# A change to a kernel

A Trainium2 kernel in Tile. Each change is traced through the code before it is run; then its result is given, and at the end why.

## The inputs

From the reference program:

~~~python
D_MODEL = 1024
BATCH = 1
SEQ = 256
DEPTH = 2
CONV_WIDTH = 512
CONV_A_K = 3
N_HEADS = 8
HEAD_DIM = 64
ATTN_WIDTH = N_HEADS * HEAD_DIM
ROT_DIM = HEAD_DIM // 4
ROPE_THETA = 500000.0
MOBA_BLOCK = 256
MOBA_TOPK = 3
Q_CHUNK = 64
LRU_WIDTH = 512
LRU_BLOCKS = 8
LRU_BLOCK_DIM = LRU_WIDTH // LRU_BLOCKS
CONV_C_K = 4
LRU_C = 8.0
N_BRANCHES = 3
IN_COLS = 3 * CONV_WIDTH + 3 * ATTN_WIDTH + 2 * LRU_WIDTH + N_BRANCHES * D_MODEL
D_FF = 2816
N_EXPERTS = 8
TOP_K = 2
EXPERT_FF = 3584
EPS = 1e-6
NEG = -1e30
kernel_name = "hybrid_gated_conv_moba_rglru_moe"
_drawn_inputs = setup_inputs
def setup_inputs(seed: int = 0) -> dict:
    key = jax.random.key(seed)
    ks = iter(jax.random.split(key, 32))
    L = DEPTH
    n_dense = (DEPTH + 1) // 2
    n_moe = DEPTH // 2
    def nrm(shape, fan_in):
        return jax.random.normal(next(ks), shape, jnp.float32) * (fan_in ** -0.5)
    def gain(shape):
        return 1.0 + 0.02 * jax.random.normal(next(ks), shape, jnp.float32)
    def bias(shape):
        return 0.02 * jax.random.normal(next(ks), shape, jnp.float32)
    a0 = jax.random.uniform(next(ks), (L, LRU_WIDTH), jnp.float32, 0.9, 0.999)
    return {
        "x": jax.random.normal(next(ks), (BATCH, SEQ, D_MODEL), jnp.float32),
        "norm_mix": gain((L, D_MODEL)),
        "w_in": nrm((L, D_MODEL, IN_COLS), D_MODEL),
        "conv_a_w": nrm((L, CONV_A_K, CONV_WIDTH), CONV_A_K),
        "wo_a": nrm((L, CONV_WIDTH, D_MODEL), CONV_WIDTH),
        "q_norm": gain((L, HEAD_DIM)),
        "k_norm": gain((L, HEAD_DIM)),
        "wo_b": nrm((L, ATTN_WIDTH, D_MODEL), ATTN_WIDTH),
        "conv_c_w": nrm((L, CONV_C_K, LRU_WIDTH), CONV_C_K),
        "conv_c_b": bias((L, LRU_WIDTH)),
        "rg_w_r": nrm((L, LRU_BLOCKS, LRU_BLOCK_DIM, LRU_BLOCK_DIM), LRU_BLOCK_DIM),
        "rg_b_r": bias((L, LRU_WIDTH)),
        "rg_w_i": nrm((L, LRU_BLOCKS, LRU_BLOCK_DIM, LRU_BLOCK_DIM), LRU_BLOCK_DIM),
        "rg_b_i": bias((L, LRU_WIDTH)),
        "rg_lambda": jnp.log(a0 / (1.0 - a0)),
        "wo_c": nrm((L, LRU_WIDTH, D_MODEL), LRU_WIDTH),
        "w_o": nrm((L, D_MODEL, D_MODEL), D_MODEL),
        "norm_ffn": gain((L, D_MODEL)),
        "ffn_w_gate": nrm((n_dense, D_MODEL, D_FF), D_MODEL),
        "ffn_w_up": nrm((n_dense, D_MODEL, D_FF), D_MODEL),
        "ffn_w_down": nrm((n_dense, D_FF, D_MODEL), D_FF),
        "moe_router": nrm((n_moe, D_MODEL, N_EXPERTS), D_MODEL),
        "moe_w_gate": nrm((n_moe, N_EXPERTS, D_MODEL, EXPERT_FF), D_MODEL),
        "moe_w_up": nrm((n_moe, N_EXPERTS, D_MODEL, EXPERT_FF), D_MODEL),
        "moe_w_down": nrm((n_moe, N_EXPERTS, EXPERT_FF, D_MODEL), EXPERT_FF),
    }
def setup_inputs(seed=0):
    import zlib
    import numpy as np
    out = dict(_drawn_inputs(seed))
    spreads = {}
    factors = {'q_norm': 4.356, 'k_norm': 6.474, 'rg_b_r': 8.0, 'rg_b_i': 6.767}
    for name, (base, spread) in spreads.items():
        noise = np.random.default_rng([zlib.crc32(name.encode()), seed]).standard_normal(out[name].shape)
        drawn = base * np.exp(spread * noise) if base else spread * noise
        out[name] = __import__('jax').numpy.asarray(drawn.astype(out[name].dtype))
    for name, factor in factors.items():
        out[name] = (out[name] * factor).astype(out[name].dtype)
    return out
~~~

## The kernel

This version passes the check below.

~~~python
from collections import deque
import numpy as np
import concourse.bass as bass
import concourse.tile as tile
from concourse import mybir
from concourse._compat import with_exitstack
F32 = mybir.dt.float32
FR = mybir.dt.float32r
I32 = mybir.dt.int32
AF = mybir.ActivationFunctionType
OP = mybir.AluOpType
AX = mybir.AxisListType
PSUM = bass.MemoryType.PSUM
P = 128
D = 1024
KT = 8
S = 256
L = 2
NH = 8
NE = 8
F1 = 2816
FT1 = F1 // P
F2 = 3584
NC2 = F2 // 512
EPS = 1e-6
CAP = 128
RAWS = 6
AHEAD = 2
RATE = 1.25
MRATE = 0.34
TURN = 5
K_ID, K_SUT, K_IOTA, K_MASK = 0, 128, 256, 384
K_COS = 640
K_SIN = 896
K_HSEL = 1152
K_TRI = 1154
K_N = 1218
Q_NM = 0
Q_NF = 16
Q_CA = 32
Q_CC = 56
Q_CB = 88
Q_BR = 96
Q_BI = 104
Q_LAM = 112
Q_QK = 120
Q_RT = 128
Q_N = 192
SWAP = list(range(8, 16)) + list(range(8)) + list(range(16, 32))
XA, BA, CA, QQ, KK, VV, XC, GC, GATE = range(9)
def _b(ap, pos, shape):
    return ap.unsqueeze(pos).to_broadcast(shape)
@with_exitstack
def trunk(ctx, tc, xt, cst, par, rgw, w_in, w_br, w_o, f_gu, f_d, m_g, m_u, m_d, out):
    nc = tc.nc
    dve, act, pe = nc.vector, nc.scalar, nc.tensor
    const = ctx.enter_context(tc.tile_pool(name="const", bufs=1))
    state = ctx.enter_context(tc.tile_pool(name="state", bufs=1))
    raws = ctx.enter_context(tc.tile_pool(name="raws", bufs=6))
    parts = ctx.enter_context(tc.tile_pool(name="parts", bufs=3))
    acts = ctx.enter_context(tc.tile_pool(name="acts", bufs=2))
    xs = [state.tile([P, 4, S], F32, tag=f"x{i}", name=f"x{i}") for i in range(2)]
    def xk(k):
        return xs[k // 4][:, k % 4]
    def x2(k):
        return xs[k // 4][:, k % 4:k % 4 + 2]
    par_t = const.tile([P, Q_N], F32, name="par_t")
    cst_t = const.tile([P, K_N], F32, name="cst_t")
    ones = const.tile([P, P], F32, name="ones")
    nc.gpsimd.memset(ones, 1.0)
    act.dma_start(par_t, par)
    for j in range(4):
        nc.sync.dma_start(x2(2 * j), xt[:, 2 * j:2 * j + 2])
    ident = cst_t[:, K_ID:K_ID + P]
    sut = cst_t[:, K_SUT:K_SUT + P]
    iota = cst_t[:, K_IOTA:K_IOTA + P]
    mask = cst_t[:, K_MASK:K_MASK + 256]
    cosT = cst_t[:, K_COS:K_COS + 256]
    sinT = cst_t[:, K_SIN:K_SIN + 256]
    hsel = cst_t[:, K_HSEL:K_HSEL + 2]
    tri = cst_t[:, K_TRI:K_TRI + 64].rearrange("p (a b) -> p a b", a=8)
    router = par_t[:, Q_RT:Q_RT + 64].rearrange("p (k e) -> p k e", k=KT)
    eps_t = const.tile([P, 1], F32, name="eps_t")
    dve.memset(eps_t, EPS)
    act.activation(const.tile([P, 1], F32, name="warm"), eps_t, AF.Square)
    sp2 = const.tile([P, 8], F32, name="sp2")
    sp4 = const.tile([P, 8], F32, name="sp4")
    hb = const.tile([P, 16], F32, name="hb")
    def softplus_consts():
        lam = par_t[:, Q_LAM:Q_LAM + 8]
        dve.tensor_scalar(hb, par_t[:, Q_BR:Q_BR + 16], 0.5, None, OP.mult)
        t = [const.tile([P, 8], F32, name=f"spt{i}") for i in range(5)]
        a, e, s, q, w = t
        dve.tensor_scalar(a, lam, -1.0, None, OP.mult)
        dve.tensor_tensor(a, a, lam, OP.max)
        act.activation(e, a, AF.Exp, scale=-1.0)
        dve.tensor_scalar(s, e, 2.0, None, OP.add)
        dve.reciprocal(s, s)
        dve.tensor_tensor(s, s, e, OP.mult)
        dve.tensor_tensor(q, s, s, OP.mult)
        dve.memset(w, 1.0 / 15)
        for n in (13, 11, 9, 7, 5, 3, 1):
            dve.tensor_tensor(w, w, q, OP.mult)
            dve.tensor_scalar(w, w, 1.0 / n, None, OP.add)
        dve.tensor_tensor(w, w, s, OP.mult)
        dve.tensor_scalar(a, lam, -1.0, 0.0, OP.mult, OP.max)
        dve.tensor_scalar(w, w, 2.0, None, OP.mult)
        dve.tensor_tensor(w, w, a, OP.add)
        dve.tensor_scalar(sp2, w, -2.0, None, OP.mult)
        dve.tensor_scalar(sp4, w, -4.0, None, OP.mult)
    U, H = 1024, 2048
    def load(raw, src, o, n, pieces=1):
        n = min(n - o, H)
        step = n // pieces
        for i in range(0, n, step):
            nc.sync.dma_start(raw[:, i:i + step], src[:, o + i:o + i + step])
        return raw
    def unit():
        return raws.tile([P, H], F32, tag="raw", name="raw")
    def tiles(src, n, new=unit, pieces=1):
        st = {}
        def get(i):
            o = i * U
            if o % H == 0:
                st["raw"] = load(new(), src, o, n, pieces)
            return split(st["raw"], o % H, min(U, n - o))
        return get
    def split(raw, o, n):
        hi = parts.tile([P, U], FR, tag="whi", name="whi")
        lo = parts.tile([P, U], FR, tag="wlo", name="wlo")
        r = raw[:, o:o + n]
        act.copy(hi[:, :n], r)
        dve.tensor_tensor(lo[:, :n], r, hi[:, :n].bitcast(F32), OP.subtract)
        return hi, lo
    def mm3(ps, wh, wl, at, xh, xl, first, last):
        n = len(xh)
        for k in range(n):
            w = wh[:, (at + k) * P:(at + k + 1) * P]
            pe.matmul(ps, w, xh[k], start=first and k == 0, stop=False)
            pe.matmul(ps, w, xl[k], start=False, stop=False)
        for k in range(n):
            pe.matmul(ps, wl[:, (at + k) * P:(at + k + 1) * P], xh[k], start=False, stop=last and k == n - 1)
    def split_act(hi, lo, src, scale=None):
        if scale is None:
            act.copy(hi, src)
            dve.tensor_tensor(lo, src, hi.bitcast(F32), OP.subtract)
        else:
            act.activation(hi, src, AF.Copy, scale=scale)
            dve.scalar_tensor_tensor(lo, src, scale, hi.bitcast(F32), OP.mult, OP.subtract)
    def two(shape, name):
        t = acts.tile([P, 2] + shape[1:], FR, tag="hx", name=name)
        return t[:, 0], t[:, 1]
    psums = []
    def bank(tag, bufs, name):
        return psums[-1].tile([P, 512], F32, tag=tag, bufs=bufs, name=name)
    def bank2(tag, bufs, name):
        return bank(tag, bufs, name).rearrange("p (a b) -> p a b", a=2)
    class Flow:
        def __init__(self):
            self.ahead = deque()
            self.queue = deque()
            self.lag = []
            self.rate, self.due = 1.0, 0.0
        def push(self, *fs):
            self.queue.extend(fs)
        def soon(self, *fs):
            self.lag.extend(fs)
        def settle(self):
            while self.lag:
                lag, self.lag = self.lag, []
                for f in lag:
                    f()
        def flush(self, n=None):
            while self.queue and (n is None or n > 0):
                self.queue.popleft()()
                n = None if n is None else n - 1
        def until(self, mark):
            while mark not in done:
                self.queue.popleft()()
        def step(self, prep, mm):
            self.ahead.append((prep(), mm))
            if len(self.ahead) > AHEAD:
                self.run()
        def run(self):
            w, mm = self.ahead.popleft()
            lag, self.lag = self.lag, []
            mm(w)
            for f in lag:
                f()
            self.due = min(self.due + self.rate, 3.0)
            self.flush(int(self.due))
            self.due -= int(self.due)
        def end(self):
            while self.ahead:
                self.run()
    flow = Flow()
    done = set()
    def blocks(src, nk, xs, evac, pieces=1, single=False):
        st = {}
        get = tiles(src, nk * 512, pieces=pieces)
        def mm(i):
            def f(w):
                xh, xl = ([x[:, k] for k in range(nk)] if not isinstance(x, list) else x for x in xs())
                hi, lo = w
                n = U // (nk * P)
                for b in range(n):
                    blk_ = i * n + b
                    if blk_ % 2 == 0 or single:
                        st["ps"] = bank2("mm", 3, "ps_mm")
                    mm3(st["ps"][:, blk_ % 2], hi, lo, b * nk, xh, xl, True, True)
                    if single:
                        evac(blk_, st["ps"][:, blk_ % 2])
                    elif blk_ % 2 == 1:
                        evac(blk_ // 2, st["ps"])
            return f
        for i in range(nk * 512 // U):
            flow.step(lambda i=i: get(i), mm(i))
    class Norm:
        def __init__(self, col):
            self.g = par_t[:, col:col + KT]
            self.xh, self.xl = two([P, KT, S], "xg")
            self.ps = bank("sm", 3, "ps_st")
        def pair(self, j):
            self.split(j)
            self.square(j)
            if j == 3:
                flow.soon(self.sums, self.finish)
        def split(self, j):
            for k in (2 * j, 2 * j + 1):
                split_act(self.xh[:, k], self.xl[:, k], xk(k), self.g[:, k:k + 1])
        def square(self, j):
            sq = acts.tile([P, 2, S], F32, tag="sq", bufs=2, name="sq")
            act.activation(sq, x2(2 * j), AF.Square)
            if j == 0:
                self.sq = sq
            else:
                dve.tensor_tensor(self.sq, self.sq, sq, OP.add)
        def sums(self):
            for b in range(2):
                pe.matmul(self.ps[:, :S], ones, self.sq[:, b], start=b == 0, stop=b == 1)
        def finish(self):
            rstd = acts.tile([P, S], F32, tag="rstd", name="rstd")
            act.activation(rstd, self.ps[:, :S], AF.Sqrt, bias=eps_t, scale=1.0 / D)
            dve.reciprocal(rstd, rstd)
            self.rstd, self._rb = rstd, _b(rstd, 1, [P, 2, S])
        @property
        def rb(self):
            return self._rb
        def raw_parts(self):
            return self.xh, self.xl
        def parts(self):
            return self.hh, self.hl
        def normed(self):
            def one(j):
                def f():
                    if j == 0:
                        self.hh, self.hl = two([P, KT, S], "xn")
                    t = acts.tile([P, 2, S], F32, tag="sq", bufs=2, name="xr")
                    dve.tensor_tensor(t, x2(2 * j), self.rb, OP.mult)
                    for b in range(2):
                        k = 2 * j + b
                        split_act(self.hh[:, k], self.hl[:, k], t[:, b], self.g[:, k:k + 1])
                return f
            return [one(j) for j in range(4)]
    class Norms:
        def __init__(self, col):
            self.col = col
        def pair(self, j):
            if j == 0:
                self.norm = Norm(self.col)
            self.norm.pair(j)
    def mixer(l, norm, mp):
        def t2(name, bufs=2, dt=F32):
            return mp.tile([P, 2, S], dt, tag=name, bufs=bufs, name=name)
        rg_t = mp.tile([P, 2, 4, P], F32, tag="rg", name="rg")
        flow.push(lambda: nc.sync.dma_start(rg_t, rgw[l]))
        late, lateA = [], []
        xcp = mp.tile([P, 4, S + 3], F32, tag="xcp", name="xcp")
        nc.gpsimd.memset(xcp[:, :, 0:3], 0.0)
        xcv = [t2("xcv") for _ in range(2)]
        gl = [t2("gl") for _ in range(2)]
        ccw = par_t[:, Q_CC + 16 * l:Q_CC + 16 * l + 16].rearrange("p (k b) -> p k b", k=4)
        ccb = par_t[:, Q_CB + 4 * l:Q_CB + 4 * l + 4]
        def ev_xc(j, ps):
            act.copy(xcp[:, 2 * j:2 * j + 2, 3:S + 3], ps)
            def conv():
                for b in range(2):
                    f = 2 * j + b
                    o = xcv[j][:, b]
                    act.activation(o, xcp[:, f, 3:S + 3], AF.Identity, bias=ccb[:, f:f + 1], scale=ccw[:, 3, f:f + 1])
                    for k in range(3):
                        dve.scalar_tensor_tensor(o, xcp[:, f, k:k + S], ccw[:, k, f:f + 1], o, OP.mult, OP.add)
            late.append(conv)
        def ev_gc(j, ps):
            g = gl[j]
            act.copy(g, ps)
            def gelu():
                w = t2("gt", 3)
                act.activation(w, g, AF.Square, scale=0.044715 ** 0.5)
                dve.scalar_tensor_tensor(w, w, 1.0, g, OP.add, OP.mult)
                act.activation(w, w, AF.Tanh, scale=0.7978845608028654)
                dve.scalar_tensor_tensor(g, w, 1.0, g, OP.add, OP.mult)
            late.append(gelu)
        co = {}
        def recur(j):
            st = {}
            def gates():
                z = [bank2("sm", 3, "ps_z") for _ in range(2)]
                tr, ti = t2("l1", 1), t2("l2", 1)
                for i, t in ((0, tr), (1, ti)):
                    for b in range(2):
                        pe.matmul(z[i][:, b], rg_t[:, i, 2 * j + b], xcv[j][:, b], start=True, stop=True)
                    for b in range(2):
                        c = 8 * i + 4 * l + 2 * j + b
                        act.activation(t[:, b], z[i][:, b], AF.Tanh, bias=hb[:, c:c + 1], scale=0.5)
                st.update(tr=tr, ti=ti)
            def decay():
                tr, ti = st["tr"], st["ti"]
                a, w = t2("l3", 1), t2("l4", 1)
                for b in range(2):
                    f = 4 * l + 2 * j + b
                    act.activation(a[:, b], tr[:, b], AF.Exp, bias=sp4[:, f:f + 1], scale=sp4[:, f:f + 1])
                    act.activation(tr[:, b], tr[:, b], AF.Tanh, bias=sp2[:, f:f + 1], scale=sp2[:, f:f + 1])
                dve.scalar_tensor_tensor(w, a, 1.0, tr, OP.add, OP.mult)
                dve.tensor_scalar(w, w, 0.0, None, OP.min)
                dve.tensor_scalar(a, w, 1.0, None, OP.add)
                dve.scalar_tensor_tensor(w, a, 1.0, w, OP.add, OP.mult)
                dve.scalar_tensor_tensor(ti, ti, 1.0, xcv[j], OP.add, OP.mult)
                act.activation(w, w, AF.Sqrt, scale=-1.0)
                st.update(a=a, w=w)
            def scan():
                a, w, ti, tr = st["a"], st["w"], st["ti"], st["tr"]
                dve.tensor_tensor(ti, ti, w, OP.mult)
                for b in range(2):
                    dve.tensor_tensor_scan(tr[:, b], a[:, b], ti[:, b], 0.0, op0=OP.mult, op1=OP.add)
                dve.scalar_tensor_tensor(ti, gl[j], 0.25, tr, OP.mult, OP.mult)
                if j == 0:
                    co["h"] = mp.tile([P, 4, S], FR, tag="brh", bufs=2, name="ch")
                    co["l"] = mp.tile([P, 4, S], FR, tag="brl", bufs=2, name="cl")
                split_act(co["h"][:, 2 * j:2 * j + 2], co["l"][:, 2 * j:2 * j + 2], ti)
                if j == 1:
                    done.add(f"c{l}")
            return [gates, decay, scan]
        cv = {}
        qk = [[None] * 2 for _ in range(2)]
        ps_st = bank("at", 2, "ps_q")
        ps_s = ps_st[:, 0:32].rearrange("p (i t h) -> p i t h", i=2, t=2)
        def ev_qk(i):
            gain = par_t[:, Q_QK + 4 * l + 2 * i:Q_QK + 4 * l + 2 * i + 2]
            def ev(j, ps):
                sh = t2("gt", 3)
                sq = t2("gt", 3)
                r = mp.tile([P, 2, S], F32, tag=f"qk{i}{j}", name=f"qk{i}{j}")
                act.activation(sq, ps, AF.Square)
                dve.stream_shuffle(sh, ps, SWAP)
                dve.scalar_tensor_tensor(r, ps, gain[:, 0:1], _b(cosT, 1, [P, 2, S]), OP.mult, OP.mult)
                def sums():
                    for b in range(2):
                        for tt in range(2):
                            f = 2 * j + b
                            pe.matmul(ps_s[:, i, tt, 2 * f:2 * f + 2], sq[:, b, tt * P:tt * P + P], hsel, start=True, stop=True)
                flow.soon(sums)
                dve.scalar_tensor_tensor(sh, sh, gain[:, 1:2], _b(sinT, 1, [P, 2, S]), OP.mult, OP.mult)
                dve.tensor_tensor(r, r, sh, OP.add)
                qk[i][j] = r
            return ev
        rqk = mp.tile([P, 2, 2, 8], F32, tag="rqk", name="rqk")
        rq = rqk[:, 0]
        def qk_stats():
            act.activation(rqk, ps_s, AF.Sqrt, bias=eps_t)
            dve.reciprocal(rqk, rqk)
            kx = mp.tile([P, 2, 8, 64], F32, tag="xcp", name="kx")
            for t in range(2):
                act.copy(kx[:, t], _b(rqk[:, 1, t], 2, [P, 8, 64]))
            cv["kx"] = kx
        def k_scale(j):
            def f():
                pk = bank2("sm", 3, "ps_k")
                for b in range(2):
                    f_ = 2 * j + b
                    for t in range(2):
                        w = cv["kx"][:, t, 2 * f_:2 * f_ + 2].rearrange("p h d -> p (h d)")
                        pe.matmul(pk[:, b, t * P:t * P + P], w, ident, start=True, stop=True)
                dve.tensor_tensor(qk[1][j], qk[1][j], pk, OP.mult)
            return f
        v = mp.tile([P, 2, 512], F32, tag="v", name="v")
        def values():
            st = {}
            get = tiles(w_in[l, VV], 4096)
            def mm(i):
                def f(w):
                    hi, lo = w
                    if i == 0:
                        st["ps"] = [bank("mm", 3, "ps_v") for _ in range(2)]
                    hh, hl = norm.raw_parts()
                    for t in range(2):
                        ts = slice(t * P, t * P + P)
                        for xs, w in ((hh, hi), (hl, hi), (hh, lo)):
                            for k in (2 * i, 2 * i + 1):
                                o = (k % 2) * 512
                                pe.matmul(st["ps"][t], xs[:, k, ts], w[:, o:o + 512], start=k == 0 and w is hi and xs is hh,
                                          stop=k == KT - 1 and w is lo)
                    if i == 3:
                        ps, rt = bank("sm", 3, "ps_t"), mp.tile([P, 2], F32, tag="rt", name="rt")
                        for t in range(2):
                            pe.matmul(ps[:, t:t + 1], norm.rstd[:, t * P:t * P + P], ident[:, 0:1], start=True, stop=True)
                        dve.tensor_copy(rt, ps[:, 0:2])
                        for t in range(2):
                            act.activation(v[:, t], st["ps"][t], AF.Copy, scale=rt[:, t:t + 1])
                return f
            for i in range(4):
                flow.step(lambda i=i: get(i), mm(i))
        def ev_xa(j, ps):
            if j == 0:
                cv["xa"] = [t2("xa") for _ in range(2)]
                cv["ua"] = mp.tile([P, 4, S + 2], F32, tag="ua", name="ua")
                nc.gpsimd.memset(cv["ua"][:, :, 0:2], 0.0)
                cv["ah"] = mp.tile([P, 4, S], FR, tag="brh", bufs=2, name="ah")
                cv["al"] = mp.tile([P, 4, S], FR, tag="brl", bufs=2, name="al")
            dve.tensor_tensor(cv["xa"][j], ps, norm.rb, OP.mult)
        caw = par_t[:, Q_CA + 12 * l:Q_CA + 12 * l + 12].rearrange("p (k b) -> p k b", k=3)
        def ev_ca(j, ps):
            ua, xa = cv["ua"], cv["xa"]
            dve.tensor_tensor(ua[:, 2 * j:2 * j + 2, 2:S + 2], xa[j], ps, OP.mult)
            def conv():
                for b in range(2):
                    f = 2 * j + b
                    o = xa[j][:, b]
                    act.activation(o, ua[:, f, 2:S + 2], AF.Copy, scale=caw[:, 2, f:f + 1])
                    for k in range(2):
                        dve.scalar_tensor_tensor(o, ua[:, f, k:k + S], caw[:, k, f:f + 1], o, OP.mult, OP.add)
            def out():
                dve.tensor_tensor(xa[j], xa[j], cv["ba", j], OP.mult)
                split_act(cv["ah"][:, 2 * j:2 * j + 2], cv["al"][:, 2 * j:2 * j + 2], xa[j])
                if j == 1:
                    done.add(f"a{l}")
            lateA.extend([conv, out])
        def ev_ba(j, ps):
            cv["ba", j] = t2(f"l{j + 1}", 1)
            dve.tensor_tensor(cv["ba", j], ps, norm.rb, OP.mult)
        bo = {}
        def pair(f):
            hv = [slice(64 * i, 64 * i + 64) for i in range(2)]
            spans = ((0, slice(0, 128)), (1, slice(128, 384)))
            st = {}
            def scores():
                pss = [bank("at", 2, "ps_s") for _ in range(2)]
                q, k = qk[0][f // 2][:, f % 2], qk[1][f // 2][:, f % 2]
                for i, ps in enumerate(pss):
                    pe.matmul(ps[:, 0:128], q[hv[i], 0:128], k[hv[i], 0:128], start=True, stop=True)
                for i, ps in enumerate(pss):
                    pe.matmul(ps[:, 128:384], q[hv[i], 128:256], k[hv[i]], start=True, stop=True)
                st["sm"] = []
                for i, ps in enumerate(pss):
                    h = 2 * f + i
                    sm = mp.tile([P, 384], F32, tag="sm", bufs=4, name="sm")
                    mx = mp.tile([P, 6], F32, tag="mx", bufs=4, name="mx")
                    for t, sl in spans:
                        dve.tensor_tensor_reduce(sm[:, sl], ps[:, sl], mask[:, 128:256] if t == 0 else mask, rq[:, t, h:h + 1], -3e38,
                                                 OP.add, OP.max, mx[:, t:t + 1])
                    dve.tensor_scalar(mx[:, 0:2], mx[:, 0:2], -0.125, None, OP.mult)
                    for t, sl in spans:
                        act.activation(sm[:, sl], sm[:, sl], AF.Exp, bias=mx[:, t:t + 1], scale=0.125,
                                       accum_out=mx[:, 2 + t:3 + t])
                    dve.reciprocal(mx[:, 4:6], mx[:, 2:4])
                    for t, sl in spans:
                        act.activation(sm[:, sl], sm[:, sl], AF.Copy, scale=mx[:, 4 + t:5 + t])
                    st["sm"].append(sm)
            def turn():
                st["pT"] = []
                for sm in st["sm"]:
                    pt = bank("sm", 3, "ps_pt")
                    for i in range(3):
                        pe.transpose(pt[:, i * P:i * P + P], sm[:, i * P:i * P + P], ident)
                    pT = mp.tile([P, 384], F32, tag="pT", bufs=2, name="pT")
                    act.copy(pT, pt[:, 0:384])
                    st["pT"].append(pT)
            def values():
                po = bank("sm", 3, "ps_o")
                hs = [slice((2 * f + i) * 64, (2 * f + i) * 64 + 64) for i in range(2)]
                for i, pT in enumerate(st["pT"]):
                    pe.matmul(po[hv[i], 0:256], v[:, 0, hs[i]], pT[:, 0:256], start=True, stop=False)
                for i, pT in enumerate(st["pT"]):
                    pe.matmul(po[hv[i], 128:256], v[:, 1, hs[i]], pT[:, 256:384], start=False, stop=True)
                if f == 0:
                    bo["h"] = mp.tile([P, 4, S], FR, tag="brh", bufs=2, name="bh")
                    bo["l"] = mp.tile([P, 4, S], FR, tag="brl", bufs=2, name="bl")
                split_act(bo["h"][:, f], bo["l"][:, f], po[:, 0:256])
                if f == 3:
                    done.add(f"b{l}")
            return scores, turn, values
        mg = mp.tile([P, KT, S], F32, tag="mg", name="mg")
        mo = {}
        def branch(i, n, ys, mark=None):
            sig = {}
            for hf in range(2):
                def ev_g(j, ps):
                    t = t2("gt", 3)
                    act.activation(t, ps, AF.Tanh, scale=0.5)
                    sig[j] = t
                def ev_y(j, ps, hf=hf):
                    q = 4 * hf + 2 * j
                    m = mg[:, q:q + 2]
                    if n == 0:
                        dve.scalar_tensor_tensor(m, sig[j], 1.0, ps, OP.add, OP.mult)
                    else:
                        dve.scalar_tensor_tensor(sig[j], sig[j], 1.0, ps, OP.add, OP.mult)
                        dve.tensor_tensor(m, m, sig[j], OP.add)
                    if n == 2:
                        if q == 0:
                            mo["h"], mo["l"] = two([P, KT, S], "mo")
                        split_act(mo["h"][:, q:q + 2], mo["l"][:, q:q + 2], m, 0.5)
                blocks(w_in[l, GATE + 2 * i + hf], KT, norm.parts, ev_g)
                if mark is not None:
                    flow.until(mark)
                blocks(w_br[l, i, hf], 4, ys, ev_y)
        flow.push(*norm.normed())
        blocks(w_in[l, XA], KT, norm.raw_parts, ev_xa, pieces=2 if l == 0 else 1)
        values()
        flow.push(*norm.normed())
        blocks(w_in[l, BA], KT, norm.raw_parts, ev_ba)
        blocks(w_in[l, QQ], KT, norm.parts, ev_qk(0))
        if l == 0:
            flow.push(softplus_consts)
        blocks(w_in[l, KK], KT, norm.parts, ev_qk(1))
        blocks(w_in[l, CA], KT, norm.parts, ev_ca)
        flow.push(qk_stats, k_scale(0), k_scale(1))
        hs = [pair(f) for f in range(4)]
        flow.push(hs[0][0], hs[1][0])
        flow.rate = RATE
        blocks(w_in[l, XC], KT, norm.parts, ev_xc)
        flow.push(*lateA)
        blocks(w_in[l, GC], KT, norm.parts, ev_gc)
        lq = deque([lambda i=i: late[i]() for i in range(4)] + recur(0) + recur(1))
        for f in range(4):
            flow.push(hs[f][1], lq.popleft(), hs[f][2])
            if f < 2:
                flow.push(hs[f + 2][0])
            flow.push(lq.popleft())
        flow.push(*lq)
        branch(0, 0, lambda: (cv["ah"], cv["al"]), f"a{l}")
        branch(1, 1, lambda: (bo["h"], bo["l"]), f"b{l}")
        flow.rate = 1.0
        branch(2, 2, lambda: (co["h"], co["l"]), f"c{l}")
        flow.end()
        return lambda: (mo["h"], mo["l"])
    def mix_out(l, ms, after, end=True):
        for hf in range(2):
            def ev_o(j, ps, hf=hf):
                q = 4 * hf + 2 * j
                dve.tensor_tensor(x2(q), x2(q), ps, OP.add)
                after(q // 2)
            def ev_1(b, ps, hf=hf):
                k = 4 * hf + b
                dve.tensor_tensor(xk(k), xk(k), ps, OP.add)
                if b % 2 == 1:
                    after(k // 2)
            blocks(w_o[l, hf], KT, ms, ev_o if end else ev_1, single=not end)
        if end:
            flow.end()
    def ffn(norm, after, fp):
        th = fp.tile([P, FT1, S], FR, name="th")
        tl = fp.tile([P, FT1, S], FR, name="tl")
        flow.push(*norm.normed())
        hold = {}
        def ev(c, late):
            def f(j, ps):
                if j == 0:
                    s = fp.tile([P, 2, S], F32, tag="s", bufs=2, name="s")
                    if not late:
                        dve.tensor_tensor(s, ps, norm.rb, OP.mult)
                        act.activation(s, s, AF.Silu)
                    else:
                        act.activation(s, ps, AF.Silu)
                    hold["s"] = s
                else:
                    s = hold["s"]
                    if not late:
                        dve.tensor_tensor(s, s, norm.rb, OP.mult)
                    dve.tensor_tensor(s, s, ps, OP.mult)
                    split_act(th[:, 2 * c:2 * c + 2], tl[:, 2 * c:2 * c + 2], s)
            return f
        for c in range(F1 // 256):
            late = c > 1
            blocks(f_gu[c], KT, norm.parts if late else norm.raw_parts, ev(c, late))
        for m in range(KT):
            st = {}
            get = tiles(f_d[m], FT1 * P)
            def mm(i, m=m, st=st):
                def f(w):
                    hi, lo = w
                    if i == 0:
                        st["ps"] = bank("mm", 3, "ps_d")
                    o, n = 8 * i, min(8, FT1 - 8 * i)
                    mm3(st["ps"][:, :S], hi, lo, 0, [th[:, o + k] for k in range(n)], [tl[:, o + k] for k in range(n)],
                        i == 0, i == 2)
                    if i == 2:
                        dve.tensor_tensor(xk(m), xk(m), st["ps"][:, :S], OP.add)
                        if m % 2 == 1:
                            after(m // 2)
                return f
            for i in range(3):
                flow.step(lambda i=i, get=get: get(i), mm(i))
        flow.end()
    class Moe:
        def __init__(self, ep):
            self.ep = ep
            self.n_raw = 0
            self.x = self.more = None
            self.g = par_t[:, Q_NF + 8:Q_NF + 16]
        def tile(self, shape, name, dt=F32, bufs=1, tag=None):
            return self.ep.tile(shape, dt, tag=tag or name, bufs=bufs, name=name)
        def pair(self, j):
            if j == 0:
                self.acc = self.tile([P, 2, D], "acc")
                self.h2h, self.h2l = two([P, 2, D], "h2")
                self.ps_l = [bank("sm", 3, "ps_l") for _ in range(2)]
                self.ps_v = [bank(t, b, "ps_v") for t, b in (("sm", 3), ("at", 2))]
                self.exact = acts.tile([P, 2, P], FR, tag="rstd", name="exact")
                act.copy(self.exact[:, 0], sut)
                act.copy(self.exact[:, 1], ones)
                self.gr = self.tile([P, KT, 8], "gr")
                dve.tensor_tensor(self.gr, router, _b(self.g, 2, [P, KT, 8]), OP.mult)
            sq = acts.tile([P, 2, S], F32, tag="sq", bufs=2, name="sq")
            if j == 2:
                self.warm = self.tile([P, 1], "warm")
                act.activation(self.warm, eps_t, AF.Sqrt)
            act.activation(sq, x2(2 * j), AF.Square)
            def sums():
                for t in range(2):
                    for k in (2 * j, 2 * j + 1):
                        pe.matmul(self.ps_l[t][:, 0:8], xk(k)[:, t * P:t * P + P], self.gr[:, k], start=k == 0, stop=k == KT - 1)
                if j == 3:
                    self.logits()
            def squares():
                for t in range(2):
                    for k in (2 * j, 2 * j + 1):
                        pe.matmul(self.ps_v[t][:, 0:1], sq[:, k % 2, t * P:t * P + P], ones[:, 0:1], start=k == 0, stop=k == KT - 1)
            def turn():
                ps = bank2(*(("mm", 3) if j < 3 else ("sm", 3)), "ps_tr")
                for t in range(2):
                    for b in range(2):
                        pe.transpose(ps[:, t, b * P:b * P + P], xk(2 * j + b)[:, t * P:t * P + P], ident)
                c = slice(256 * j, 256 * j + 256)
                act.copy(self.h2h[:, :, c], ps)
                act.copy(self.acc[:, :, c], ps)
                def low():
                    dve.tensor_tensor(self.h2l[:, :, c], self.acc[:, :, c], self.h2h[:, :, c].bitcast(F32), OP.subtract)
                if j < 3:
                    low()
                else:
                    self.low = low
            flow.soon(sums, squares, turn)
        def logits(self):
            self.lg = self.tile([P, 2, 8], "lg")
            for t in range(2):
                dve.tensor_copy(self.lg[:, t], self.ps_l[t][:, 0:8])
        def route(self):
            T = self.tile
            lg, self.rt = self.lg, T([P, 2], "rt")
            for t in range(2):
                act.activation(self.rt[:, t:t + 1], self.ps_v[t][:, 0:1], AF.Sqrt, bias=eps_t, scale=1.0 / D)
            act.activation(self.warm, self.rt[:, 0:1], AF.Silu)
            sq, sel = acts.tile([P, 2, S], F32, tag="sq", bufs=2, name="gt"), T([P, 2, 8], "sel", FR)
            gt, eq = (sq[:, i, 0:128].rearrange("p (t a b) -> p t a b", t=2, a=8) for i in range(2))
            la, lb = _b(lg, 2, [P, 2, 8, 8]), _b(lg, 3, [P, 2, 8, 8])
            dve.tensor_tensor(gt, la, lb, OP.is_gt)
            dve.tensor_tensor(eq, la, lb, OP.is_equal)
            dve.tensor_tensor(eq, eq, _b(tri, 1, [P, 2, 8, 8]), OP.mult)
            dve.tensor_tensor(gt, gt, eq, OP.add)
            cnt = T([P, 2, 8], "cnt")
            dve.tensor_reduce(cnt, gt, AX.X, OP.add)
            dve.tensor_scalar(sel, cnt, 1.5, None, OP.is_lt)
            ps_r = bank("sm", 3, "ps_r")
            pe.matmul(ps_r[:, 0:16], self.exact[:, 0], sel.rearrange("p t e -> p (t e)"), start=True, stop=False)
            pe.matmul(ps_r[:, 8:16], self.exact[:, 1], sel[:, 0], start=False, stop=True)
            self.rk = T([P, 2, 8], "rk")
            dve.scalar_tensor_tensor(self.rk, ps_r[:, 0:16].rearrange("p (t e) -> p t e", t=2), 1.0, sel.bitcast(F32), OP.add, OP.mult)
            self.oh0 = self.places(0, self.rk)
            self.low()
            self.sel = sel.bitcast(F32)
        def weigh(self):
            T = self.tile
            lg, sel, rt = self.lg, self.sel, self.rt
            dve.reciprocal(rt, rt)
            ps_n, cmax = bank("sm", 2, "ps_n"), T([P, 1], "cmax")
            pe.matmul(ps_n[:, 0:8], ones, sel[:, 0], start=True, stop=False)
            pe.matmul(ps_n[:, 0:8], ones, sel[:, 1], start=False, stop=True)
            dve.tensor_reduce(cmax, ps_n[:, 0:8], AX.X, OP.max)
            self.cint = T([P, 1], "cint", I32)
            dve.tensor_copy(self.cint, cmax)
            cf, m1 = T([P, 2, 8], "cf"), T([P, 2], "m1")
            dve.tensor_tensor(lg, lg, _b(rt, 2, [P, 2, 8]), OP.mult)
            dve.tensor_reduce(m1, lg, AX.X, OP.max)
            dve.tensor_tensor(cf, lg, _b(m1, 2, [P, 2, 8]), OP.subtract)
            act.activation(cf, cf, AF.Tanh, scale=0.5)
            den = T([P, 2, 8], "den")
            dve.tensor_scalar(den, cf, -1.0, 1.0, OP.mult, OP.add)
            dve.reciprocal(den, den)
            dve.scalar_tensor_tensor(cf, cf, 1.0, den, OP.add, OP.mult)
            dve.tensor_tensor(cf, cf, sel, OP.mult)
            dve.tensor_reduce(m1, cf, AX.X, OP.add)
            dve.reciprocal(m1, m1)
            self.rc = T([P, 2, 8, 2], "rc")
            dve.tensor_copy(self.rc[:, :, :, 0], _b(rt, 2, [P, 2, 8]))
            dve.tensor_tensor(self.rc[:, :, :, 1], cf, _b(m1, 2, [P, 2, 8]), OP.mult)
        def places(self, p, rk):
            oh = self.tile([P, 2, 2, P], "oh", FR)
            shape = [P, 2, 2, P]
            dve.tensor_tensor(oh, iota.unsqueeze(1).unsqueeze(1).to_broadcast(shape), _b(rk[:, :, 2 * p:2 * p + 2], 3, shape), OP.is_equal)
            return oh
        def gather(self, p, oh, tag, bufs):
            if self.x is None:
                self.x = self.tile([P, 2, 3, KT, P], "x_e", FR)
            x = self.x[:, :, 0:2] if p % 2 == 0 else self.x[:, :, 0:3:2]
            fs, hold = [], {}
            for f in range(KT + 1):
                def one(f=f):
                    if f:
                        evac(f - 1)
                    if f < KT:
                        hold[f] = bank2(tag, bufs, "ps_x")[:, 0]
                        for i, src in enumerate((self.h2h, self.h2l)):
                            for t in range(2):
                                pe.matmul(hold[f], src[:, t, f * P:f * P + P], oh[:, t].rearrange("p e s -> p (e s)"),
                                          start=i + t == 0, stop=i + t == 2)
                fs.append(one)
            def evac(f):
                ps = hold[f].rearrange("p (e s) -> p e s", e=2)
                split_act(x[:, 0, :, f], x[:, 1, :, f], ps, self.g[:, f:f + 1])
            return x, fs
        def slots(self, p, oh):
            ps = bank("sm", 2, "ps_rs")
            for e in range(2):
                for t in range(2):
                    pe.matmul(ps[:, 2 * e:2 * e + 2], oh[:, t, e].bitcast(F32), self.rc[:, t, 2 * p + e], start=t == 0, stop=t == 1)
            rs = self.tile([P, 2, 2], "rs", bufs=2)
            dve.tensor_copy(rs, ps[:, 0:4].rearrange("p (e i) -> p e i", e=2))
            return rs
        def back(self, e, oh):
            ps = bank("sm", 2, "ps_c")
            for t in range(2):
                pe.transpose(ps[:, t * P:t * P + P], oh[:, t, e % 2].bitcast(F32), ident)
            ct = acts.tile([P, S], FR, tag="rstd", name="ct")
            act.copy(ct, ps[:, 0:S])
            return ct
        def unit(self):
            r = self.n_raw % (8 + RAWS)
            self.n_raw += 1
            if 2 <= r < 2 + RAWS:
                return self.ep.tile([P, H], F32, tag="raw", bufs=RAWS, name="raw")
            if r < 6 + RAWS:
                return unit()
            if self.more is None:
                self.more = acts.tile([P, 2, H], F32, tag="hx", name="more")
            return self.more[:, r - 6 - RAWS]
        def experts(self, rk, first):
            st = {}
            rk = rk or (lambda: self.rk)
            def gate_up(e, c, i, later=False):
                src = (m_g, m_u)[i]
                hold = {}
                get = tiles(src[e, c], 4096, self.unit)
                def mm(n):
                    def f(w):
                        hi, lo = w
                        x = st["x", e // 2][:, :, e % 2]
                        if n == 0:
                            hold["ps"] = bank("gu", 4, "ps_gu")
                        ps = hold["ps"]
                        for i_, w in ((0, hi), (1, hi), (0, lo)):
                            for k in (2 * n, 2 * n + 1):
                                o = (k % 2) * 512
                                pe.matmul(ps, x[:, i_, k], w[:, o:o + 512], start=k == 0 and w is hi and i_ == 0,
                                          stop=k == KT - 1 and w is lo)
                        if n == 3:
                            rs = st["rs", e // 2][:, e % 2, 0:1]
                            if i == 0:
                                s = acts.tile([P, 512], F32, tag="sq", bufs=2, name="s")
                                act.activation(s, ps, AF.Silu, scale=rs)
                                st["s", e, c] = s
                            else:
                                s = st["s", e, c]
                                dve.scalar_tensor_tensor(s, ps, rs, s, OP.mult, OP.mult)
                    return f
                fs = [lambda n=n: flow.step(lambda: get(n), mm(n)) for n in range(4)]
                if later:
                    return fs
                for f in fs:
                    f()
            def turn(e, c):
                s = st["s", e, c]
                ps = bank("sm", 2, "ps_tt")
                for i in range(4):
                    pe.transpose(ps[:, i * P:i * P + P], s[:, i * P:i * P + P], ident)
                if (e, c) == seq[-1]:
                    t = raws.tile([P, 2, 512], FR, tag="raw", name="t")
                else:
                    t = state.tile([P, 2, 512], FR, tag="x1", name="t")
                split_act(t[:, 0], t[:, 1], ps)
                st["t", e, c] = t
            def down(e, c):
                get = tiles(m_d[e, c], 4096, self.unit, 2 if (e, c) == seq[-1] else 1)
                def mm(n):
                    def f(w):
                        hi, lo = w
                        if c == 0 and n == 0:
                            st["y", e] = [bank("y", 2, "ps_y") for _ in range(2)]
                        t, q = st["t", e, c], n // 2
                        y = st["y", e][q]
                        a, z = c == 0 and n % 2 == 0, c == NC2 - 1 and n % 2 == 1
                        for i, w in ((0, hi), (1, hi), (0, lo)):
                            for b in range(2):
                                k = 2 * (n % 2) + b
                                pe.matmul(y, t[:, i, k * P:k * P + P], w[:, b * 512:b * 512 + 512],
                                          start=a and w is hi and i + b == 0, stop=z and w is lo and b == 1)
                        if z:
                            end = (e, c) == seq[-1]
                            pool, tag = (raws, "raw") if end and q else (state, "x0")
                            ys = pool.tile([P, 2, 512], FR, tag=tag, name="y")
                            split_act(ys[:, 0], ys[:, 1], y, st["rs", e // 2][:, e % 2, 1:2])
                            fs = [combine(e, ys, q, t) for t in range(2)]
                            if end and q == 0:
                                fs = [lambda fs=fs: flow.soon(*fs)]
                            flow.soon(*fs)
                    return f
                for n in range(4):
                    flow.step(lambda n=n: get(n), mm(n))
            def combine(e, ys, q, t):
                def f():
                    ps = bank(*(("gu", 4) if e == NE - 1 else ("sm", 2)), "ps_cb")
                    for i in range(2):
                        pe.matmul(ps, st["ct", e][:, t * P:t * P + P], ys[:, i], start=i == 0, stop=i == 1)
                    c = slice(q * 512, q * 512 + 512)
                    a = self.acc[:, t, c]
                    dve.tensor_tensor(a, a, ps, OP.add)
                    if e == NE - 1:
                        nc.sync.dma_start(out[t * P:t * P + P, c], a)
                return f
            def begin(p, oh=None, tag="sm", bufs=2):
                def f():
                    o = self.places(p, rk()) if oh is None else oh
                    st["x", p], fs = self.gather(p, o, tag, bufs)
                    flow.queue.extendleft(reversed(fs + [lambda: st.update({("rs", p): self.slots(p, o), ("oh", p): o})]))
                return f
            flow.rate = 1.0
            seq = [(e, c) for e in range(NE) for c in range(NC2)]
            def start():
                if first:
                    begin(0, self.oh0, "gu", 4)()
                    flow.flush(KT + 1)
                    flow.queue.extendleft((lambda: None, self.weigh))
                else:
                    begin(0)()
                    flow.flush()
            def rest():
                for n, (e, c) in enumerate(seq):
                    todo = (gate_up(e, c, 0, True) if n else head[AHEAD:]) + gate_up(e, c, 1, True)
                    for i, f in enumerate(todo):
                        f()
                        if n and i == TURN:
                            turn(*seq[n - 1])
                    if n:
                        down(*seq[n - 1])
                    else:
                        flow.rate = MRATE
                    if c == 2:
                        flow.push(lambda e=e: st.update({("ct", e): self.back(e, st["oh", e // 2])}))
                    if c == 3 and e % 2 == 1 and e + 1 < NE:
                        flow.push(begin(e // 2 + 1))
                turn(*seq[-1])
                down(*seq[-1])
                flow.end()
                flow.settle()
                flow.flush()
            head = gate_up(0, 0, 0, True)
            for i in range(AHEAD):
                head[i]()
            return start, rest
    PE, DVE, ACT = mybir.EngineType.PE, mybir.EngineType.DVE, mybir.EngineType.Activation
    with tc.tile_pool(name="psA", bufs=1, space=PSUM) as ps:
        psums.append(ps)
        norm = Norm(Q_NM)
        for j in range(4):
            norm.split(j)
        flow.soon(*[lambda j=j: norm.square(j) for j in range(4)], norm.sums, norm.finish)
        flow.push(lambda: nc.sync.dma_start(cst_t, cst))
        with tc.tile_pool(name="mix0", bufs=1) as pool:
            ms = mixer(0, norm, pool)
        nxt = Norms(Q_NF)
        mix_out(0, ms, nxt.pair)
        norm = nxt.norm
        nxt = Norms(Q_NM + 8)
        with tc.manual_schedule(engines={PE}), tc.tile_pool(name="ffn", bufs=1) as pool:
            ffn(norm, nxt.pair, pool)
        with tc.tile_pool(name="mix1", bufs=1) as pool:
            ms = mixer(1, nxt.norm, pool)
        ep = ctx.enter_context(tc.tile_pool(name="moe", bufs=1))
        m = Moe(ep)
        mix_out(1, ms, m.pair, False)
        start, rest = m.experts(None, True)
        flow.settle()
        flow.flush()
        m.route()
    with tc.tile_pool(name="psB", bufs=1, space=PSUM) as ps:
        psums.append(ps)
        start()
        with tc.manual_schedule(engines={PE, DVE, ACT}):
            rest()
        rk2 = m.tile([P, 2, 8], "rk2")
        dve.tensor_scalar(rk2, m.rk, float(-CAP), None, OP.add)
        most = nc.values_load(m.cint[0:1, 0:1], min_val=0, max_val=S)
        with tc.If(most > CAP):
            start, rest = m.experts(lambda: rk2, False)
            start()
            rest()
def _consts():
    c = np.zeros((P, K_N), np.float32)
    p = np.arange(P)
    c[:, K_ID:K_ID + P] = np.eye(P)
    d = p % 64
    c[:, K_SUT:K_SUT + P] = p[:, None] < p[None, :]
    c[:, K_IOTA:K_IOTA + P] = p[None, :] + 1
    c[:, K_MASK + P:K_MASK + 2 * P] = np.where(p[None, :] <= p[:, None], 0.0, -1e30)
    inv = np.float32(500000.0) ** (-np.arange(0, 16, 2, dtype=np.float32) / np.float32(16))
    ang = np.arange(S, dtype=np.float32)[None, :] * inv.astype(np.float32)[:, None]
    cos, sin = np.cos(ang), np.sin(ang)
    c[:, K_COS:K_COS + S] = 1.0
    for m in range(P):
        if d[m] < 16:
            c[m, K_COS:K_COS + S] = cos[d[m] % 8]
            c[m, K_SIN:K_SIN + S] = sin[d[m] % 8] * (-1.0 if d[m] < 8 else 1.0)
    c[:, K_HSEL] = (p < 64) / 64.0
    c[:, K_HSEL + 1] = (p >= 64) / 64.0
    e = np.arange(8)
    c[:, K_TRI:K_TRI + 64] = (e[None, :] < e[:, None]).reshape(1, 64)
    return c
def _feat(a, n):
    a = np.asarray(a)
    a = a.reshape(a.shape[:-1] + (n, P))
    return np.moveaxis(a, -1, 0).reshape(P, -1)
def _layout(i):
    i = {k: np.asarray(v) for k, v in i.items()}
    d = np.arange(64)
    partner = np.where(d < 8, d + 8, np.where(d < 16, d - 8, d))
    qk = []
    for l in range(L):
        for g in (i["q_norm"][l], i["k_norm"][l]):
            qk += [np.tile(g, 2), np.tile(g[partner], 2)]
    par = np.concatenate([
        _feat(i["norm_mix"], 8), _feat(i["norm_ffn"], 8), _feat(i["conv_a_w"], 4), _feat(i["conv_c_w"], 4),
        _feat(i["conv_c_b"], 4), _feat(i["rg_b_r"], 4), _feat(i["rg_b_i"], 4), _feat(i["rg_lambda"], 4),
        np.stack(qk, 1), i["moe_router"][0].reshape(KT, P, NE).transpose(1, 0, 2).reshape(P, 64)], 1)
    rg = np.zeros((L, P, 2, 4, P), np.float32)
    for n, w in enumerate((i["rg_w_r"], i["rg_w_i"])):
        for b in range(8):
            o = 64 * (b % 2)
            rg[:, o:o + 64, n, b // 2, o:o + 64] = w[:, b]
    def cols(w, width):
        k, n = w.shape[-2:]
        w = w.reshape(w.shape[:-2] + (k // P, P, n // width, width))
        m = w.ndim
        return w.transpose(tuple(range(m - 4)) + (m - 2, m - 3, m - 4, m - 1))
    def fixed(w):
        c = cols(w, P)
        s = c.shape
        c = c.reshape(s[:-4] + (s[-4] // 4, 4) + s[-3:])
        c = np.moveaxis(c, -4, -3)
        return c.reshape(c.shape[:-3] + (-1,))
    w_in = fixed(i["w_in"]).copy()
    w_in[:, VV] = cols(i["w_in"], 512)[:, VV].reshape(L, P, 4096)
    w_br = np.stack([fixed(i[n]) for n in ("wo_a", "wo_b", "wo_c")], 1)
    w_o = fixed(i["w_o"])
    g, u = (cols(i[n][0], P).reshape(F1 // 256, 2, P, 1024) for n in ("ffn_w_gate", "ffn_w_up"))
    f_gu = np.concatenate([g, u], 1).transpose(0, 2, 1, 3).reshape(F1 // 256, P, 4096)
    f_d = cols(i["ffn_w_down"][0], P).reshape(KT, P, FT1 * P)
    m_g, m_u = (cols(i[n][0], 512).reshape(NE, NC2, P, 4096) for n in ("moe_w_gate", "moe_w_up"))
    m_d = i["moe_w_down"][0].reshape(NE, NC2, 4, P, 2, 512).transpose(0, 1, 3, 4, 2, 5).reshape(NE, NC2, P, 4096)
    xt = i["x"][0].T.reshape(KT, P, S).transpose(1, 0, 2)
    a = dict(xt=xt, cst=_consts(), par=par, rgw=rg, w_in=w_in, w_br=w_br, w_o=w_o, f_gu=f_gu, f_d=f_d, m_g=m_g, m_u=m_u, m_d=m_d)
    return {k: np.ascontiguousarray(v) for k, v in a.items()}
def kernel(**inputs):
    import concourse.bacc as bacc
    from concourse.bass_utils import run_bass_kernel_spmd
    arrays = {f"in_{k}": v for k, v in _layout(inputs).items()}
    nc = bacc.Bacc("TRN2", target_bir_lowering=False, num_devices=1)
    args = [nc.dram_tensor(k, a.shape, mybir.dt.from_np(a.dtype), kind="ExternalInput").ap() for k, a in arrays.items()]
    args.append(nc.dram_tensor("out_0_dram", (S, D), F32, kind="ExternalOutput").ap())
    with tile.TileContext(nc) as tc:
        trunk(tc, *args)
    r = run_bass_kernel_spmd(nc, [arrays], core_ids=[0])
    return r.results[0]["out_0_dram"].reshape(1, S, D)
~~~

## The check

Each version is built for the chip and then run in the instruction-level simulator with its race detector on. The run must end, and the outputs must be finite and agree with the reference within bounds. A version can fail by a data race, a semaphore race, a deadlock, NaN or inf, wrong values, a read of memory that it has not written, or a refusal by the build. The simulator fills memory that was never written with NaN and refuses most reads of bytes that still belong to an earlier tile. Tile gives a tile its slot at its first write; tiles of one tag take their slots in the order in which the code first writes them, while other ready work may be reordered; a deadlock over slots is found when the kernel is built.

## Change 1, to the kernel above

~~~diff
--- before.py
+++ after.py
@@ -885,7 +885,7 @@
             norm.split(j)
         flow.soon(*[lambda j=j: norm.square(j) for j in range(4)], norm.sums, norm.finish)
         flow.push(lambda: nc.sync.dma_start(cst_t, cst))
-        with tc.tile_pool(name="mix0", bufs=1) as pool:
+        with tc.manual_schedule(engines={PE}), tc.tile_pool(name="mix0", bufs=1) as pool:
             ms = mixer(0, norm, pool)
         nxt = Norms(Q_NF)
         mix_out(0, ms, nxt.pair)
@@ -893,7 +893,7 @@
         nxt = Norms(Q_NM + 8)
         with tc.manual_schedule(engines={PE}), tc.tile_pool(name="ffn", bufs=1) as pool:
             ffn(norm, nxt.pair, pool)
-        with tc.tile_pool(name="mix1", bufs=1) as pool:
+        with tc.manual_schedule(engines={PE}), tc.tile_pool(name="mix1", bufs=1) as pool:
             ms = mixer(1, nxt.norm, pool)
         ep = ctx.enter_context(tc.tile_pool(name="moe", bufs=1))
         m = Moe(ep)
~~~

### Trace

1. Three spots are touched, all wrapping existing code.
   - Hunk 1: `mixer(0, norm, pool)` is now traced under `tc.manual_schedule(engines={PE})`. Its pool is still "mix0", bufs=1.
   - Hunk 2: the same for `mixer(1, nxt.norm, pool)` with "mix1".
   - No shape, index, tag, dtype or instruction changes. What changes is that TensorE's stream in both mixers is held to the order in which the code issues it, as already in `ffn`. ACT, DVE, Pool and the DMA queues remain with the scheduler.

2. Space and operands: nothing new is allocated and no operand moves, so neither needs a sum. The open question is one of order: does any matmul, in code order, wait for a slot whose release needs a later matmul? A free scheduler can run ready later work first; a fixed TensorE order cannot.

3. PSUM tag "mm", 3 buffers. `blocks` takes one bank per two blocks and evacuates it at once. `values` holds two banks over four steps and ends with `act.activation(v[:, t], st["ps"][t], ...)` at i == 3. At most two are held at a time, so code order suffices.

4. PSUM tag "at", 2 buffers. `ps_st` is written by `sums` in `ev_qk` and last read by `qk_stats`, which is queued before `hs[0][0]`. Each `scores` takes two banks, and its own `tensor_tensor_reduce` reads free them. The SBUF tag "sm", bufs=4, holds scores 0 and 1; `scores` 2 follows `turn` 0, which reads the first pair. No later matmul is needed by the slot order here.

5. Tags "l1" and "l2", one buffer each: `cv["ba", j]` is last read by `out` in `lateA`, queued ahead of `gates`. `recur(0)` ends with `scan` before `recur(1)` starts. This order is consistent as well.

6. Tag "xcp", one buffer because the pool has bufs=1. Two tiles share it.
   - `xcp = mp.tile([P, 4, S + 3], F32, tag="xcp", ...)`, first written at the mixer's start by `nc.gpsimd.memset(xcp[:, :, 0:3], 0.0)`.
   - `kx = mp.tile([P, 2, 8, 64], F32, tag="xcp", ...)`, first written in `qk_stats` by `act.copy(kx[:, t], ...)`.
   - Sizes are 4144 and 4096 bytes per partition, so one slot serves both, but not together.
   - xcp is last read by `conv` from `late`, for j = 0 and 1, after `ev_xc` copies the XC matmuls' banks into it. kx can start only after that.

7. Where the users of kx fall on TensorE, with AHEAD = 2. By the end of the CA block about 22 runs have occurred in mixer 0, against 11 queued functions, so the queue is empty when `flow.push(qk_stats, k_scale(0), k_scale(1))` is reached. Two CA units are still pending. At rate 1.25 the next runs go:
   - CA unit 2, then `qk_stats`;
   - CA unit 3, then `k_scale(0)`;
   - XC unit 0, then `k_scale(1)`;
   - XC unit 1, then `scores`.
   
   XC units 2 and 3 run during GC's steps. `conv` itself is issued from `lq`, later still.

8. Closing the loop: `k_scale(0)` issues `pe.matmul(pk[:, b, ...], w, ident, ...)` with w taken from kx. That waits for the ACT copy into kx, which waits for xcp's release, which waits for both `conv`s. The `conv`s need `ev_xc`'s copies, hence all four XC units' matmuls, and those stand behind `k_scale(0)` in the fixed TensorE order. The cycle is PE → kx → xcp → XC on PE.

9. Could kx take the slot first? No: tiles of one tag are first written in code order, and the memset comes before `qk_stats`. Freeing ACT and DVE does not help, since the XC sums exist only after TensorE runs them. With TensorE free, XC and its `conv`s could run ahead of `k_scale`, consistent with the earlier version passing.

10. Mixer 1 has the same tags and pushes, so it holds the same cycle, though mixer 0 meets it first. Data orderings remain automatic, so races and wrong values are not expected. The printed lines do not define `manual_schedule`; the reading that it keeps code order on PE is the one its name and argument support. The forecast is a slot deadlock in "mix0", certain on every schedule and found when the kernel is built.

Verdict before the run: it deadlocks (chance of passing: 4 in 100).

### Result

The version deadlocked.

~~~text
DeadlockException: Deadlock detected!
Tile kx_941 (needed by I-942, InstTensorCopy from kernel.py::374) is waiting for a slot of tag 'xcp' of pool 'mix0' (bufs=1); all of that tag's slots are held by xcp_115.
Tile whi_1016 (needed by I-1018, InstTensorCopy from kernel.py::132) is waiting for a slot of tag 'whi' (without tag= or offset=, a tile's tag is its name) of pool 'parts' (bufs=3); all of that tag's slots are held by whi_910, whi_944, whi_981.
Tile raw_1497 (needed by I-1498, InstDMACopy from kernel.py::116) is waiting for a slot of tag 'raw' (without tag= or offset=, a tile's tag is its name) of pool 'raws' (bufs=6); all of that tag's slots are held by raw_1097, raw_1166, raw_1235, raw_1315, raw_1419, raw_979.
If the tiles on a line above must be live at the same time, raise bufs= for their tag or give some of them another tag.
  line 989, in kernel: with tile.TileContext(nc) as tc:
~~~

## Trying a fix

Step 8 found it: kx_941, first written by the copy I-942, waits for slot 'xcp' of 'mix0' (bufs=1), held by xcp_115; the 'whi' and 'raw' waits follow. kx needs another slot: 'mg', whose own tile is written only after `k_scale`, adds no bytes.

~~~diff
--- before.py
+++ after.py
@@ -370,5 +370,5 @@
             act.activation(rqk, ps_s, AF.Sqrt, bias=eps_t)
             dve.reciprocal(rqk, rqk)
-            kx = mp.tile([P, 2, 8, 64], F32, tag="xcp", name="kx")
+            kx = mp.tile([P, 2, 8, 64], F32, tag="mg", name="kx")
             for t in range(2):
                 act.copy(kx[:, t], _b(rqk[:, 1, t], 2, [P, 8, 64]))
~~~

kx takes 'mg' first; `flow.until(mark)` drains both `k_scale` calls before any `ev_y` writes mg, in both mixers. Its 4096 bytes fit within mg's 8192, so space is unchanged. The remaining risk is 'brh'/'brl': three tiles share two slots and `scan` may wait for ah, but branch 0's matmuls and the intervening 'sm' banks need nothing from that scan. A pass is likely. Chance of passing: 88 in 100.

The patched version passed the check.

The pass, on the simulator and not on a chip, confirms that the loop over the slot is gone in both mixers. The patch cures the fault and keeps both order lines; what it adds is that mg waits for `k_scale`'s reads. One forecast reason is false: `flow.until(mark)` drains neither `k_scale` call. Both are flushed by XC unit 0, as step 7 lists, so they still come before any `ev_y` writes mg.

## Why change 1 failed

The deciding rule is the stated one: a tile gets its slot at its first write, and tiles of one tag in code order. Under `manual_schedule` a matmul that waits for the second tile holds back every later matmul, including those that the first tile's release needs. In the kernel that passed first, the same lines stood, but TensorE was free to run XC ahead of `k_scale`.

On a chip. The build stops while the instructions are being ordered, so no program exists and nothing reaches a chip.

The trace in hindsight. Steps 6 to 8 decided it and hold. Recounted: 4 × 259 × 4 = 4144 bytes and 2 × 8 × 64 × 4 = 4096; 24 steps less 2 ahead give 22 runs; 11 queued functions; at rate 1.25 the flushes fall as step 7 lists. Step 1 miscounts: the diff changes two lines, one in each hunk, not three spots; the `ffn` line is unchanged context. Nothing later rests on that count. Step 10 says that mixer 1 has the same pushes, but `softplus_consts` is pushed only for `l == 0`; the cycle does not depend on it.

The trace passes over "brh" and "brl", each with two slots for three tiles; the patched version's pass shows that they close no loop.

Step 10 rested on the unprinted meaning of `manual_schedule`, read from its name and argument; the message fits that reading. The same cycle in "mix1" was not shown by the failing build, which names only "mix0"; the patched version moves `kx` in both mixers.

To carry over. When a change fixes an engine's order, check each tag with more tiles than slots: whether the release that a later tile waits for needs work that the engine issues after an instruction that needs the later tile.
